# A change to a kernel

A Trainium2 kernel in raw Bass. Each change is traced through the code before it is run; then its result is given, and at the end why.

## The inputs

From the reference program:

~~~python
D_MODEL = 1024
BATCH = 1
SEQ = 512
DEPTH = 1
ROPE_THETA = 500000.0
EPS = 1e-6
Q_BLOCK = 128
NEG = -1e30
MLA_HEADS = 8
MLA_NOPE = 64
MLA_ROPE = 32
MLA_QK = MLA_NOPE + MLA_ROPE
MLA_V = 64
MLA_Q_LORA = 768
MLA_KV_LORA = 256
NSA_HEADS = 8
NSA_KV_GROUPS = 2
NSA_REP = NSA_HEADS // NSA_KV_GROUPS
NSA_HEAD = 64
NSA_ROT = NSA_HEAD // 4
CMP_LEN = 32
CMP_STRIDE = 16
CMP_HIDDEN = 256
SEL_LEN = 64
SEL_TOP = 8
SEL_Q_BLOCK = 64
WINDOW = 256
N_NSA_BRANCH = 3
FORCE_BONUS = 1e4
KV_W = NSA_KV_GROUPS * NSA_HEAD
N_BRANCH = 2
D_FF = -(-8 * D_MODEL // (3 * 256)) * 256
N_MOD = 6
IN_SIZES = (MLA_Q_LORA, MLA_KV_LORA, MLA_ROPE, NSA_HEADS * NSA_HEAD,
            KV_W, KV_W, KV_W, KV_W, KV_W, KV_W,
            NSA_HEADS * N_NSA_BRANCH, D_MODEL, D_MODEL)
D_IN = sum(IN_SIZES)
DEPTH_2 = 2
HEAD_DIM = 64
N_HEADS = D_MODEL // HEAD_DIM
N_HEADS_A = N_HEADS // 4
N_HEADS_B = N_HEADS // 4
N_HEADS_C = N_HEADS - N_HEADS_A - N_HEADS_B
WIDTH_A = N_HEADS_A * HEAD_DIM
def setup_inputs(seed=0):
    out = dict(first_inputs(seed))
    for name, value in second_inputs(seed + 1).items():
        if name != "x":
            out[name + "_2"] = value
    return out
def setup_inputs(seed=0):
    import zlib
    import numpy as np
    out = dict(_drawn_inputs(seed))
    spreads = {}
    factors = {'norm1_gain': 8.0,
     'mla_q_a_gain': 8.0,
     'mla_kv_a_gain': 8.0,
     'mla_q_gain': 8.0,
     'mla_k_gain': 8.0,
     'nsa_q_gain': 8.0,
     'nsa_kc_gain': 8.0,
     'nsa_ks_gain': 8.0,
     'nsa_kw_gain': 8.0,
     'cmp_pos_k': 8.0,
     'cmp_w1_k': 3.048,
     'cmp_w2_k': 3.172,
     'cmp_pos_v': 4.097,
     'norm2_gain': 7.092,
     'g_mix_2': 2.992,
     'lambda_k1_2': 4.108,
     'lambda_q2_2': 2.84,
     'g_diff_2': 42.848,
     'g_ffn_2': 7.945,
     'conv_b_2': 15.498,
     'g_final_2': 22.924}
    for name, (base, spread) in spreads.items():
        noise = np.random.default_rng([zlib.crc32(name.encode()), seed]).standard_normal(out[name].shape)
        drawn = base * np.exp(spread * noise) if base else spread * noise
        out[name] = __import__('jax').numpy.asarray(drawn.astype(out[name].dtype))
    for name, factor in factors.items():
        out[name] = (out[name] * factor).astype(out[name].dtype)
    return out
~~~

## The kernel

This version passes the check below. Parts that the changes do not touch are left out, as marked.

~~~python
import math
from contextlib import ExitStack
import numpy as np
import concourse.bass as bass
from concourse import mybir
D_MODEL, SEQ = 1024, 512
P = 128
KD = D_MODEL // P
TT = SEQ // P
LAYERS = 2
MLA_HEADS, MLA_NOPE, MLA_ROPE, MLA_V = 8, 64, 32, 64
MLA_QK = MLA_NOPE + MLA_ROPE
Q_LORA, KV_LORA = 768, 256
HEADS, GROUPS, HD = 8, 2, 64
REP = HEADS // GROUPS
ROT = HD // 4
CMP_LEN, CMP_STRIDE, CMP_HIDDEN = 32, 16, 256
N_CMP = (SEQ - CMP_LEN) // CMP_STRIDE + 1
# ... lines 19 to 24 left out
NEG = 1e30
N_MOD = 6
TAIL = 312
# ... lines 28 to 30 left out
DIFF = 32
# ... lines 32 to 38 left out
for _name, _n in (("norm1", KD), ("norm2", KD), ("q_a", Q_LORA // P), ("kv_a", KV_LORA // P),
                  ("mix", LAYERS * KD), ("ffn", LAYERS * KD), ("final", KD), ("ada_b", N_ADA),
                  ("conv_w", LAYERS * 3 * 2 * FB), ("conv_b", LAYERS * 2 * FB)):
    COLS[_name] = sum(n for _, n in COLS.values()), _n
NCOL = sum(n for _, n in COLS.values())
ROWS = {}
for _name, _n in (("mla_q", MLA_QK), ("mla_k", MLA_QK), ("q", HD), ("kc", HD), ("ks", HD), ("kw", HD),
                  ("diff", LAYERS * HD), ("lq1", LAYERS * DIFF), ("lk1", LAYERS * DIFF),
                  ("lq2", LAYERS * DIFF), ("lk2", LAYERS * DIFF)):
    ROWS[_name] = sum(n for _, n in ROWS.values()), _n
NROW = sum(n for _, n in ROWS.values())
# ... lines 50 to 56 stand in the diff
    a = 6.28125
    b = float(np.float32(round((2 * math.pi - a) * 2 ** 20) / 2 ** 20))
    c = float(np.float32(2 * math.pi - a - b))
    return a, b, c
def build(nc, xT_d, slabs_d, ada_d, c_d, cols_d, rows_d, consts_d, strips_d, pos_d, cpos_d,
# ... lines 62 to 66 left out
    with ctx:
        def sb(name, shape, dt=f32):
            return ctx.enter_context(nc.sbuf_tensor(name, shape, dt))
        def sem(name):
            return ctx.enter_context(nc.semaphore(name))
        xT = sb("xT", [P, KD, SEQ])
        raw = sb("raw", [P, 2, SLAB])
        w_hi = sb("w_hi", [P, 2, SLAB], f32r)
        w_lo = sb("w_lo", [P, 2, SLAB], f32r)
        aux = sb("aux", [P, 2, D_MODEL])
        cols = sb("cols", [P, NCOL])
        rows = sb("rows", [P, NROW])
        consts = sb("consts", [P, NCONST])
        strip2 = sb("strip2", [P, SEQ])
        mod = sb("mod", [P, N_ADA])
        trig = sb("trig", [P, 2, TT, N_FREQ])
        ctrig = sb("ctrig", [P, 2, ROT // 2])
        posi = sb("posi", [P, 2 * TT + 1], i32)
        stats = sb("stats", [P, 256])
        small = sb("small", [P, 64])
        zero_c = sb("zero_c", [P, 2])
        negmax = sb("negmax", [P, 8])
        rowsum = sb("rowsum", [P, 4, TT])
        arena_at = -(-nc.sbuf_base // 32) * 32
        arena_size = 122880
        sb("arena", [P, arena_size // 4])
        def at(name, offset, shape, dt=f32):
            n = 4 * int(np.prod(shape[1:]))
            assert offset + n <= arena_size, (name, offset + n)
            return nc.alloc_sbuf_tensor_at(name, shape, dt, offset=arena_at + offset)
        z_tail = at("z_tail", 0, [P, TT, TAIL])
        z = at("z", 4992, [P, 4, TT, 512])
        h_hi = at("h_hi", 37760, [P, KD, SEQ], f32r)
        h_lo = at("h_lo", 54144, [P, KD, SEQ], f32r)
        cmpw = at("cmpw", 70528, [P, 2, CMP_CHUNKS, CMP_HIDDEN])
# ... lines 102 to 108 stand in the diff
        n_rope = at("n_rope", 37760, [P, 4, HEADS * TT * ROT // 2])
        n_sq2 = at("n_sq2", 66432, [P, 2, TT * GROUPS * HD])
        l_sq = at("l_sq", 41856, [P, 512])
        c_sq = at("c_sq", 58240, [P, GROUPS * HD])
        c_rope = at("c_rope", 59264, [P, 4, GROUPS * ROT // 2])
        c_stage = at("c_stage", 50048, [P, TT, 4, 2, HD])
        c_kT = at("c_kT", 58240, [P, 4, SEQ])
        flat = at("flat", 107392, [P, 2, CMP_CHUNKS, GROUPS, N_CMP])
        c_sm = at("c_sm", 50048, [P, REP, TT, 32])
        c_p = at("c_p", 62336, [P, GROUPS, REP * TT, 32])
        c_pT = at("c_pT", 54144, [P, REP * TT, P])
        otmp_n = at("otmp_n", 68480, [P, TT, HD])
        O_nsa = at("O_nsa", 103296, [P, TT, HEADS * HD])
        cmpw2 = sb("cmpw2", [P, 2, 2, HD])
        cmpp = sb("cmpp", [P, 2, CMP_CHUNKS])
# ... lines 124 to 130 stand in the diff
        kv_m = at("kv_m", 37760, [P, TT, MLA_HEADS * (MLA_NOPE + MLA_V)])
        m_sq = at("m_sq", 54144, [P, TT * MLA_HEADS * MLA_QK])
        mk_sq = at("mk_sq", 86912, [P, TT * MLA_HEADS * MLA_QK])
# ... lines 134 to 137 left out
        qT_m = at("qT_m", 70528, [P, MLA_HEADS, SEQ])
        kT_m = at("kT_m", 86912, [P, MLA_HEADS, SEQ])
# ... lines 140 to 155 left out
        a_lo = at("a_lo", 77824, [P, FB, SEQ], f32r)
        tg, tv = aux[:, 0, 0:SEQ], aux[:, 0, SEQ:2 * SEQ]
        ta, tsg = aux[:, 1, 0:SEQ], aux[:, 1, SEQ:2 * SEQ]
# ... lines 159 to 164 stand in the diff
        otmp_2 = at("otmp_2", 120832, [P, TT, HD])
        sq_2 = at("sq_2", 116736, [P, TT * 4 * HD])
        o_hi = at("o_hi", 0, [P, KD, SEQ], f32r)
        o_lo = at("o_lo", 16384, [P, KD, SEQ], f32r)
        PS = ctx.enter_context(nc.psum_tensor("PS", [P, 8, 512], f32))
        def const(name):
            a, n = CONSTS[name]
            return consts[:, a:a + n]
        def col(name, i=0, n=1):
            a = COLS[name][0]
            return cols[:, a + i:a + i + n]
        def row(name, i=0, n=None):
            a, m = ROWS[name]
# ... lines 178 to 183 stand in the diff
        rest_loaded = sem("rest_loaded")
        ada_first_loaded = [sem(f"ada_first_loaded{q}") for q in range(4)]
        cmpw_loaded = sem("cmpw_loaded")
# ... lines 187 to 207 left out
        turned = sem("turned")
        turned_act, turned_dve = sem("turned_act"), sem("turned_dve")
# ... lines 210 to 215 left out
        def _(sp):
# ... lines 217 to 219 left out
            def load_slab(slot, n):
                src = slabs_d[n] if isinstance(n, int) else slabs_d[ds(n, 1)].rearrange("o p f -> (o p) f")
                sp.dma_start(raw[:, slot, :], src).then_inc(slab_loaded[slot], 16)
            def load_ada(slot, n):
                src = ada_d[n] if isinstance(n, int) else ada_d[ds(n, 1)].rearrange("o p f -> (o p) f")
                sp.dma_start(aux[:, slot, :], src).then_inc(ada_loaded[slot], 16)
# ... lines 226 to 229 left out
            for dst, src in ((cols[:], cols_d), (consts[:], consts_d)):
                sp.dma_start(dst, src).then_inc(const_loaded, 16)
# ... lines 232 to 235 left out
            for dst, src in ((rows[:], rows_d.partition_broadcast(P)), (strip2[:], strips_d[0]),
                             (posi[:, 0:2 * TT], pos_d), (posi[0:N_CMP, TT * 2:TT * 2 + 1], cpos_d),
                             (cmpp[:], cmpp_d), (cmpw2[:], cmpw2_d)):
                sp.dma_start(dst, src).then_inc(rest_loaded, 16)
# ... lines 240 to 270 left out
        def _(pool):
# ... lines 272 to 274 left out
            def split(slot, n, nth, first=False):
                pool.wait_ge(slab_loaded[slot], 16 * nth + 16)
                if not first:
                    pool.wait_ge(slab_used, n - 1)
                nc.gpsimd.tensor_tensor(w_hi[:, slot, :], raw[:, slot, :], zero, ALU.add).then_inc(hi_done, 1)
# ... lines 280 to 288 left out
        class Place:
            def __init__(self):
                self.meets = self.slab = self.drain = self.norms = self.bank = 0
                self.tile = self.map = self.acopies = self.dcopies = 0
                self.turn = self.turn_a = self.turn_d = self.part = self.ffn = self.conv = 0
                self.x = self.free = self.pairs = 0
        def meeting(name, eng, at_):
            def meet(n=1):
                for _ in range(n):
# ... lines 298 to 302 left out
        def slab_view(t, slot, k, n):
            return t[:, slot, 0:k * n].rearrange("p (k n) -> p k n", k=k)
# ... lines 305 to 318 left out
        def key_range(job, j):
            lo = max(0, j - 2) if job["window"] else 0
            return lo, j - lo + 1
        def job(q, k, v, out, strip=None, window=False, coef=None, mode="set"):
            return dict(q=q, k=k, v=v, out=out, strip=strip, window=window, coef=coef, mode=mode)
        def sigm(h, b):
            return z_tail[:, :, TAIL_G + 3 * h + b]
# ... lines 326 to 335 stand in the diff
                        lambda kb, h=h: kv_m[:, kb, 128 * h + 64:128 * h + 128],
# ... lines 337 to 379 stand in the diff
        c_splits = turn_split(lambda tt, i: z[:, 2, tt, 128 * i:128 * i + 128] if i < 4
                              else z[:, 3, tt, 128 * (i - 4):128 * (i - 4) + 128], c_hi, c_lo, 8,
                              [col("q_a", i) for i in range(6)] + [col("kv_a", i) for i in range(2)])
        om_splits = turn_split(lambda tt, i: O_mla[:, tt, 128 * i:128 * i + 128], OmT_hi, OmT_lo, 4)
        on_splits = turn_split(lambda tt, i: O_nsa[:, tt, 128 * i:128 * i + 128], OnT_hi, OnT_lo, 4)
        o2_splits = turn_split(lambda tt, i: O2[:, tt, 128 * i:128 * i + 128], o_hi, o_lo, 8)
        @block.tensor
        def _(pe):
# ... lines 388 to 408 left out
            def slab_tokens(slot, hi, lo, k0, nk, n, banks, halves, start, stop, ready=None,
                            banks_ready=None):
                wh, wl = slab_view(w_hi, slot, nk, n), slab_view(w_lo, slot, nk, n)
                w = n // halves
# ... lines 413 to 486 left out
            def feature_slab_fill(slot, quarter, n, hi, lo, ready=None):
                pe.wait_ge(slab_split, n + 1)
                slab_features(slot, 8, 256, lambda k: hi[:, k, :], lambda k: lo[:, k, :],
                              lambda b: 2 * quarter + b, True, True, ready=ready)
            def gates():
                ready, par = part_waits(), at_.slab % 2
                for q in range(4):
                    if q >= 2:
                        pe.wait_ge(turned_dve, at_.turn_d - (2 if q == 2 else 0))
# ... lines 496 to 501 left out
            def ffn_up():
# ... lines 503 to 512 left out
                with pe.Fori(1, FB // 4) as i:
                    pair(i, 0, True)
                    pair(i, 1, True)
                pair(FB // 4, 0, True)
# ... lines 517 to 535 stand in the diff
            def attend(jobs, ring):
                tiles = map_tiles(jobs)
                g0, m0 = at_.tile, at_.map
                copies = []
                a, d = at_.acopies, at_.dcopies
                for m, j in tiles:
                    if j == TT - 1:
                        d += 1
                        copies.append((copied_dve, d))
                    else:
                        a += 1
                        copies.append((copied_act, a))
                n = len(tiles)
                for step in range(n + VALUE_LAG):
                    if step < n:
                        m, j = tiles[step]
                        lo, nb = key_range(jobs[m], j)
                        if step >= S_BANKS:
                            pe.wait_ge(scores_masked, g0 + step - S_BANKS + 1)
                        nc.tensor.matmul(PS[:, step % S_BANKS, 0:128 * nb], jobs[m]["q"][:, 128 * j:128 * j + 128],
                                         jobs[m]["k"][:, 128 * lo:128 * (lo + nb)], start=True, stop=True
# ... lines 557 to 560 left out
                    if 0 <= u < n:
                        m, j = tiles[u]
                        lo, nb = key_range(jobs[m], j)
# ... lines 564 to 571 left out
                    if 0 <= u < n:
                        m, j = tiles[u]
                        lo, nb = key_range(jobs[m], j)
# ... lines 575 to 577 left out
                        for b in range(nb):
                            last = nc.tensor.matmul(PS[:, 6 + m % O_BANKS, 64 * j:64 * j + 64],
                                                    turned_slot(ring, u, slice(128 * b, 128 * b + 128)),
                                                    jobs[m]["v"](lo + b), start=b == 0, stop=b == nb - 1)
# ... lines 582 to 597 left out
            turn(cmp_turns)
            meet()
            meet()
            for kv in (0, 1):
                for hf in (0, 1):
                    for c in range(CMP_CHUNKS):
                        nc.tensor.matmul(PS[:, hf, 0:GROUPS * N_CMP], cmpw[:, kv, c, 128 * hf:128 * hf + 128],
                                         flat[:, kv, c, :, :], start=c == 0, stop=c == CMP_CHUNKS - 1)
                meet(2)
                for g in range(GROUPS):
                    for hf in (0, 1):
# ... lines 609 to 626 stand in the diff
                if g:
                    pe.wait_ge(c_copied, 1)
                for i in range(REP * TT):
                    last = nc.tensor.transpose(PS[0:N_CMP, 1 + i // 4, 128 * (i % 4):128 * (i % 4) + 128],
                                               c_p[:, g, i, 0:N_CMP], ident)
# ... lines 632 to 634 left out
                for i in range(REP * TT):
                    last = nc.tensor.matmul(PS[:, banks_[i // 8], 64 * (i % 8):64 * (i % 8) + 64],
                                            c_pT[0:N_CMP, i, :], c_v[0:N_CMP, g, :], start=True, stop=True)
                last.then_inc(c_valued, 1)
            meet(2)
            attend(nsa_jobs, ring_n)
            meet()
            turn(c_splits, split=True)
            base = at_.turn_d - KD
            for s in range(N_QB):
                pe.wait_ge(slab_split, at_.slab + 1)
                slab_tokens(at_.slab % 2, c_hi, c_lo, 2 * s, 2, Q_LORA, 0, 2, s == 0, s == N_QB - 1,
                            ready=lambda k: pe.wait_ge(turned_dve, base + k + 1),
                            banks_ready=(lambda tt: pe.wait_ge(turned_dve, base + 2 * tt + 2)) if s == 0 else None)
# ... lines 649 to 654 left out
            turn(mla_q_turns)
            def k_turn_ready(n):
                pe.wait_ge(mla_scaled, 1)
                if n % 2:
                    pe.wait_ge(turned_dve, q_dve + n // 2 + 1)
                else:
                    pe.wait_ge(turned_act, q_act + n // 2 + 1)
            q_act, q_dve = at_.turn_a - MLA_HEADS // 2, at_.turn_d - MLA_HEADS // 2
# ... lines 663 to 673 left out
            def om_bank_ready(b):
                if b < 4:
                    pe.wait_ge(turned_dve, on_turned - 3 + b)
# ... lines 677 to 689 left out
            for layer in range(LAYERS):
                norm(t4)
                input_tokens(f_hi, f_lo, 6)
                def two_ready(n):
                    pe.wait_ge(rotated, 5 * layer + two_turn_chunk[n] + 1)
# ... lines 695 to 702 left out
                base = at_.turn_d - 8
                project(o_hi, o_lo, N_WOUT, lambda k: pe.wait_ge(turned_dve, base + k + 1),
                        lambda b: pe.wait_ge(turned_dve, base + b + 1))
# ... lines 706 to 709 left out
        def _(act):
# ... lines 711 to 734 left out
            def evacuate(dst, n_chunks):
                with act.Fori(0, n_chunks // 2) as i:
                    for par in (0, 1):
                        act.wait_ge(slab_used, 4 * i + (at_.slab + 2 * par + 2))
# ... lines 739 to 747 stand in the diff
                for n, (_, hi, lo, gain) in enumerate(items):
                    act.wait_ge(turned, at_.turn + n + 1)
                    A(hi, PS[:, (bank0 + n) % 8, :], ACT.Copy, scale=1.0 if gain is None else gain).then_inc(turned_act, 1)
                at_.turn += len(items)
            def root(v, d):
                A(v, v, ACT.Sqrt, scale=1.0 / d, bias=eps_c[0:v.shape[0]])
            def attend(jobs, ring):
# ... lines 755 to 757 left out
                for step in range(n + TURN_LAG):
                    if step < n:
                        m, j = tiles[step]
                        _, nb = key_range(jobs[m], j)
# ... lines 762 to 764 left out
                        A(probs_slot(ring, step, slice(0, 128 * nb)), masked_slot(ring, step, 128 * nb), ACT.Exp,
                          scale=-1.0,
# ... lines 767 to 769 left out
                    if u >= 0 and tiles[u][1] != TT - 1:
                        _, nb = key_range(jobs[tiles[u][0]], tiles[u][1])
# ... lines 772 to 785 left out
            A(z_tail[:], PS[:, 0:4, 0:TAIL], ACT.Copy).then_inc(banks_drained, 1)
            at_.slab += N_TAIL
            meet()
            A(z_tail[:, :, TAIL_G:TAIL_G + 24], z_tail[:, :, TAIL_G:TAIL_G + 24], ACT.Sigmoid)
            meet()
            turn(cmp_turns)
            meet()
            A(trig[:].rearrange("p c t f -> p (c t f)"), trig[:].rearrange("p c t f -> p (c t f)"), ACT.Sin)
            A(ctrig[0:N_CMP, :, :], ctrig[0:N_CMP, :, :], ACT.Sin)
            act.wait_ge(cmpw_loaded, 16)
            meet()
            for kv in (0, 1):
                if kv == 0:
                    A(n_sq[:], z[:, 0, :, :].rearrange("p t f -> p (t f)"), ACT.Square).then_inc(heads_sq, 1)
                    A(n_sq2[:, 0, :], z[:, 1, :, 256:384], ACT.Square)
                    A(n_sq2[:, 1, :], z_tail[:, :, 0:128], ACT.Square).then_inc(heads_sq, 1)
                    act.wait_ge(heads_sum, 1)
                    A(stats[:, 0:48], stats[:, 0:48], ACT.Sqrt, scale=1.0 / HD, bias=eps_c).then_inc(heads_root, 1)
                    for tt in range(TT):
                        for i, sl in enumerate((z[:, 2, tt, :], z[:, 3, tt, 0:256], z[:, 3, tt, 256:512])):
                            last = A(l_sq[:, 0:sl.shape[1]], sl, ACT.Square,
                                     accum_out=stats[:, 100 + 4 * i + tt:101 + 4 * i + tt])
                            act.drain()
                    act.drain().then_inc(latents_sq, 1)
                else:
                    act.wait_ge(latents_sum, 1)
                    root(stats[:, 100:104], Q_LORA)
                    A(stats[:, 108:112], stats[:, 108:112], ACT.Sqrt, scale=1.0 / KV_LORA, bias=eps_c
                      ).then_inc(latents_root, 1)
                meet()
                A(c_hid[:], PS[:, 0:2, 0:GROUPS * N_CMP], ACT.Silu)
                meet(2)
                A((c_v if kv else c_k)[0:N_CMP, :, :].rearrange("p g d -> p (g d)"), PS[0:N_CMP, 2, 0:GROUPS * HD],
                  ACT.Copy)
                meet()
# ... lines 821 to 827 stand in the diff
            for g in range(GROUPS):
                act.wait_ge(c_shifted, g + 1)
                A(c_p[:, g, :, 0:N_CMP], c_sm[:, :, :, 0:N_CMP].rearrange("p r t n -> p (r t) n"), ACT.Exp,
                  scale=-1.0).then_inc(c_probs, 1)
# ... lines 832 to 834 left out
                A(c_pT[0:N_CMP, :, :].rearrange("p i q -> p (i q)"),
                  PS[0:N_CMP, 1:5, :].rearrange("p b f -> p (b f)"), ACT.Copy).then_inc(c_copied, 1)
            meet(2)
            attend(nsa_jobs, ring_n)
# ... lines 839 to 841 left out
            for tt in (0, 1):
                A(q_m[:, tt, :].rearrange("p (a b) -> p a b", a=2), PS[:, 2 * tt:2 * tt + 2, 0:Q_LORA // 2], ACT.Copy)
            meet()
            A(m_sq[:], q_m[:].rearrange("p t f -> p (t f)"), ACT.Square).then_inc(mla_sq, 1)
            act.wait_ge(mla_sum, 1)
            A(stats[:, 0:32], stats[:, 0:32], ACT.Sqrt, scale=1.0 / MLA_QK, bias=eps_c).then_inc(mla_root, 1)
            act.wait_ge(slab_used, at_.slab + N_QB + N_KVB)
            for tt in range(TT):
                A(kv_m[:, tt, :].rearrange("p (a b) -> p a b", a=2), PS[:, 2 * tt:2 * tt + 2, :], ACT.Copy)
            A(k_m[:, :, :, MLA_NOPE:MLA_QK],
              z_tail[:, :, TAIL_PE:TAIL].unsqueeze(2).to_broadcast([P, TT, MLA_HEADS, MLA_ROPE]), ACT.Copy)
            act.drain()
            A(k_m[:, :, :, 0:MLA_NOPE],
              kv_m[:].rearrange("p t (h d) -> p t h d", d=MLA_NOPE + MLA_V)[:, :, :, 0:MLA_NOPE], ACT.Copy)
            act.drain()
            A(mk_sq[:], k_m[:].rearrange("p t h d -> p (t h d)"), ACT.Square).then_inc(mla_sq, 1)
            meet()
            turn(mla_q_turns)
            act.wait_ge(mla_sum, 2)
            A(stats[:, 32:64], stats[:, 32:64], ACT.Sqrt, scale=1.0 / MLA_QK, bias=eps_c).then_inc(mla_root, 1)
            turn(mla_k_turns)
# ... lines 863 to 908 left out
            for layer in range(LAYERS):
# ... lines 910 to 920 left out
                A(stats[:, 0:16], stats[:, 0:16], ACT.Sqrt, scale=1.0 / HD, bias=eps_c).then_inc(diff_root, 1)
# ... lines 922 to 927 left out
        def _(dve):
# ... lines 929 to 933 left out
            def low_part(k, t, hi, lo, shift=None):
# ... lines 935 to 938 left out
                else:
                    V.scalar_tensor_tensor(out=lo[:, k, :], in0=t[:, k, :], scalar=shift[:, k:k + 1],
                                           in1=hi[:, k, :].bitcast(f32), op0=ALU.add, op1=ALU.subtract
                                           ).then_inc(part_low, 1)
            def norm(t, hi, lo, scale, shift=None):
# ... lines 944 to 946 left out
                for k in range(KD + 1):
                    if k < KD:
                        V.scalar_tensor_tensor(out=t[:, k, :], in0=xT[:, k, :], scalar=scale[:, k:k + 1],
                                               in1=t[:, KD, :], op0=ALU.mult, op1=ALU.mult
                                               ).then_inc(part_ready, 1)
                    if hi is not None and k > 0:
                        low_part(k - 1, t, hi, lo, shift)
# ... lines 954 to 962 left out
            def residual(n, t, factor=None):
                at_.slab += n
                def use(k):
# ... lines 966 to 971 left out
                    if k in (3, 5, 7):
                        pair = k - 3
                        dve.wait_ge(sq_ready, KD * at_.norms + pair + 2)
                        V.tensor_tensor(t[:, pair + 1, :], t[:, pair + 1, :], t[:, pair, :], ALU.add
# ... lines 976 to 984 stand in the diff
                for n, (_, hi, lo, gain) in enumerate(items):
                    dve.wait_ge(turned_act, at_.turn_a + n + 1)
                    V.scalar_tensor_tensor(out=lo, in0=PS[:, (bank0 + n) % 8, :], scalar=1.0 if gain is None else gain,
                                           in1=hi.bitcast(f32), op0=ALU.mult, op1=ALU.subtract
                                           ).then_inc(turned_dve, 1)
                at_.turn += len(items)
# ... lines 991 to 997 stand in the diff
                then(V.tensor_scalar(k, k, magic, None, ALU.subtract))
                for part in two_pi_parts():
                    then(V.scalar_tensor_tensor(out=ang, in0=k, scalar=-part, in1=ang, op0=ALU.mult, op1=ALU.add))
# ... lines 1001 to 1004 left out
            def rotate(x1, x2, cosv, sinv, tmp, n):
                shape = list(x1.shape)
                c, s = (v.unsqueeze(2).to_broadcast(shape) for v in (cosv, sinv))
                a, b, e, f = (tmp[0:shape[0], i, 0:n].rearrange("p (t h f) -> p t h f", t=shape[1], h=shape[2])
# ... lines 1009 to 1015 left out
            def scale_heads(x, inv, gain, d0=0):
                shape = list(x.shape)
                then(V.tensor_tensor(x, x, inv.rearrange("p (t h) -> p t h", t=shape[1]).unsqueeze(3)
                                     .to_broadcast(shape), ALU.mult))
                part = x[:, :, :, d0:]
                then(V.tensor_tensor(part, part, gain[0:shape[0], d0:].unsqueeze(1).unsqueeze(1)
                                     .to_broadcast(list(part.shape)), ALU.mult))
            def attend(jobs, ring):
# ... lines 1024 to 1026 left out
                for step in range(n + TAKE_LAG):
                    if step < n:
                        m, j = tiles[step]
                        _, nb = key_range(jobs[m], j)
# ... lines 1031 to 1039 left out
                    if 0 <= u < n and tiles[u][1] == TT - 1:
                        _, nb = key_range(jobs[tiles[u][0]], tiles[u][1])
# ... lines 1042 to 1111 left out
            src = z[:, 1, :, 0:256].rearrange("p t (i d) -> p t i d", i=4)
# ... lines 1113 to 1117 left out
            for kv in (0, 1):
                for half in (0, 1):
                    ps_ = slice(64 * half, 64 * half + 64)
                    for g in range(GROUPS):
                        v = c_kT[ps_, 2 * kv + g, :].rearrange("p (n m two) -> p m n two", m=8, two=2)
                        for mh in (0, 1):
                            V.tensor_tensor(flat[ps_, kv, 8 * mh:8 * mh + 8, g, :], v[:, :, mh:mh + N_CMP, half],
                                            cmpp[ps_, kv, 8 * mh:8 * mh + 8].unsqueeze(2)
                                            .to_broadcast([64, 8, N_CMP]), ALU.add)
# ... lines 1127 to 1129 left out
            def norm_heads(x, a, n, gain, c, s, tmp=n_rope):
                pn = x.shape[0]
                scale_heads(x, stats[0:pn, a:a + n], row(gain))
                rotate(x[:, :, :, 0:half], x[:, :, :, half:ROT], c, s, tmp, n * half)
            for kv in (0, 1):
# ... lines 1135 to 1145 left out
                else:
# ... lines 1147 to 1150 left out
                    norm_heads(z_tail[:, :, 0:128].rearrange("p t (h d) -> p t h d", d=HD), 40, 8, "kw", cosn, sinn)
                    dve.wait_ge(latents_root, 1)
                    then(V.reciprocal(stats[:, 100:112], stats[:, 100:112]))
                    for tt in range(TT):
                        V.tensor_scalar(z[:, 2, tt, :], z[:, 2, tt, :], stats[:, 100 + tt:101 + tt], None, ALU.mult)
                        V.tensor_scalar(z[:, 3, tt, 0:256], z[:, 3, tt, 0:256], stats[:, 100 + tt:101 + tt], None,
                                        ALU.mult)
                        V.tensor_scalar(z[:, 3, tt, 256:512], z[:, 3, tt, 256:512], stats[:, 108 + tt:109 + tt],
                                        None, ALU.mult)
                meet(4)
            meet()
# ... lines 1162 to 1168 stand in the diff
                       c_rope)
            meet(3)
            sums = stats[:, 80:112].rearrange("p (g r t) -> p g r t", g=GROUPS, r=REP)
            cm = const("cmask").rearrange("p (t n) -> p t n", t=TT)
            for g in range(GROUPS):
# ... lines 1174 to 1176 left out
                sv = PS[:, 7 * g, :].rearrange("p (r t n) -> p r t n", r=REP, t=TT)[:, :, :, 0:N_CMP]
                mv = c_sm[:, :, :, 0:N_CMP]
                for r in range(REP):
# ... lines 1180 to 1184 left out
                then(V.tensor_tensor(mvf, mvf, mn.unsqueeze(2).to_broadcast([P, REP * TT, N_CMP]), ALU.subtract
                                     ).then_inc(c_shifted, 1))
            for g in range(GROUPS):
# ... lines 1188 to 1190 left out
                then(V.tensor_reduce(out=s2, in_=c_p[:, g, :, 0:N_CMP], op=ALU.add, axis=AX.X))
                then(V.reciprocal(s2, s2))
                then(V.tensor_tensor(s3, s3, const("rowvalid").unsqueeze(1).to_broadcast([P, REP, TT]), ALU.mult))
                for r in range(REP):
                    V.tensor_tensor(s3[:, r, :], s3[:, r, :], sigm(g * REP + r, 0), ALU.mult)
# ... lines 1196 to 1198 left out
                for r in range(REP):
                    h = g * REP + r
# ... lines 1201 to 1303 left out
            for layer in range(LAYERS):
# ... lines 1305 to 1307 left out
                for chunk, parts in enumerate((((0, 8, DIFF), (256, 8, DIFF)), ((256, 4, HD),), ((0, 4, HD),),
                                               ((0, 8, HD),), ((0, 8, HD),))):
                    dve.wait_ge(banks_drained, drained + chunk + 1)
# ... lines 1311 to 1360 left out
def host_arrays(a):
# ... lines 1362 to 1397 left out
    cmp_end = np.arange(N_CMP) * CMP_STRIDE + CMP_LEN - 1
    out = {
        "xT": a["x"].reshape(SEQ, KD, P).transpose(2, 1, 0),
        "slabs": np.stack(stream),
        "ada": a["ada_w"][0].T.reshape(N_ADA, P, D_MODEL),
        "c": a["c"].reshape(-1),
        "cols": np.concatenate([column(col_src[n]) for n in COLS], 1),
        "rows": np.concatenate([row_src[n].reshape(-1) for n in ROWS]),
        "consts": shape_constants(),
        "strips": mask_strips(),
        "pos": np.concatenate([column(pos), column(pos2)], 1).astype(np.int32),
        "cpos": pos[cmp_end].reshape(-1, 1).astype(np.int32),
        "cmpw": np.stack([a[n][0].reshape(CMP_CHUNKS, P, CMP_HIDDEN).transpose(1, 0, 2)
                          for n in ("cmp_w1_k", "cmp_w1_v")], 1),
        "cmpp": np.stack([a[n][0].reshape(CMP_CHUNKS, P).T for n in ("cmp_pos_k", "cmp_pos_v")], 1),
        "cmpw2": np.stack([a[n][0].reshape(2, P, HD).transpose(1, 0, 2) for n in ("cmp_w2_k", "cmp_w2_v")], 1),
    }
    return {f"{k}_dram": np.ascontiguousarray(v) for k, v in out.items()}
def mask_strips():
    dist = np.arange(P)[:, None] - (np.arange(SEQ)[None, :] - (SEQ - P))
    window = np.where((dist >= 0) & (dist < WINDOW), 0.0, NEG)
    count = (dist <= 128).astype(int) + (dist % 4 == 0) + (dist % 16 == 0)
    dilated = np.where((dist >= 0) & (count > 0), -np.log(np.maximum(count, 1)), NEG)
    return np.stack([window, dilated]).astype(np.float32)
def shape_constants():
# ... lines 1423 to 1431 stand in the diff
~~~

## The check

Each version is built for the chip and then run in the instruction-level simulator with its race detector on. The run must end, and the outputs must be finite and agree with the reference within bounds. A version can fail by a data race, a semaphore race, a deadlock, NaN or inf, wrong values, a read of memory that it has not written, or a refusal by the build. The simulator fills memory that was never written with NaN and refuses most reads of bytes that still belong to an earlier tile.

## Change 1, to the kernel above

~~~diff
--- before.py
+++ after.py
@@ -50,7 +50,7 @@
 N_FREQ = MLA_ROPE // 2 + ROT // 2
 CONSTS = {}
 for _name, _n in (("ident", P), ("mean", P), ("freq", N_FREQ), ("rowvalid", TT), ("cmask", TT * N_CMP),
-                  ("causal", SEQ)):
+                  ("causal", SEQ), ("halves", 2), ("quarters", 4)):
     CONSTS[_name] = sum(n for _, n in CONSTS.values()), _n
 NCONST = sum(n for _, n in CONSTS.values())
 def two_pi_parts():
@@ -102,7 +102,7 @@
         t1 = at("t1", 4992, [P, KD + 1, SEQ])
         crow = at("crow", 115328, [P, D_MODEL])
         ada_first = at("ada_first", 37760, [P, 2 * KD, D_MODEL])
-        qT_n = at("qT_n", 37760, [P, 4, SEQ])
+        qT_n = at("qT_n", 70528, [P, HEADS, SEQ])
         kT_n = at("kT_n", 45952, [P, 2, SEQ])
         ring_n = at("ring_n", 50048, [P, 9, SEQ])
         n_sq = at("n_sq", 50048, [P, HEADS * TT * HD])
@@ -124,7 +124,7 @@
         c_hid = sb("c_hid", [P, 2, GROUPS * N_CMP])
         c_k = sb("c_k", [P, GROUPS, HD])
         c_v = sb("c_v", [P, GROUPS, HD])
-        c_kkT = sb("c_kkT", [P, N_CMP])
+        c_kkT = at("c_kkT", 122368, [P, N_CMP])
         q_m = at("q_m", 4992, [P, TT, MLA_HEADS * MLA_QK])
         ring_m = at("ring_m", 4992, [P, 9, SEQ])
         k_m = at("k_m", 21376, [P, TT, MLA_HEADS, MLA_QK])
@@ -159,6 +159,8 @@
         z2 = at("z2", 32768, [P, 6, TT, 512])
         t4 = at("t4", 81920, [P, KD + 1, SEQ])
         T2 = at("T2", 0, [P, 16, SEQ])
+        T2a = at("T2a", 57344, [P, 8, SEQ])
+        T2b = aux[:].rearrange("p a (b s) -> p (a b) s", s=SEQ)
         ring_2 = at("ring_2", 81920, [P, 9, SEQ])
         rope_2 = at("rope_2", 81920, [P, 4, 512])
         O2 = at("O2", 100352, [P, TT, D_MODEL])
@@ -178,6 +180,7 @@
             return rows[:, a + i:a + i + (n or m)]
         ident, mean_w = const("ident"), const("mean")
         causal = const("causal")
+        halves, quarters = const("halves"), const("quarters")
         eps_c = small[:, 0:1]
         lam_c = small[:, 2:3]
         const_loaded, crow_loaded, x_loaded = sem("const_loaded"), sem("crow_loaded"), sem("x_loaded")
@@ -326,10 +329,10 @@
         nsa_jobs = []
         for r in range(REP):
             for g in range(GROUPS):
-                h, lo = g * REP + r, 64 * g
+                h = g * REP + r
                 for b, kslot, v in ((1, 0, lambda kb, g=g: z[:, 1, kb, 384 + 64 * g:448 + 64 * g]),
                                     (2, 1, lambda kb, g=g: z_tail[:, kb, TAIL_VW + 64 * g:TAIL_VW + 64 + 64 * g])):
-                    nsa_jobs.append(job(qT_n[lo:lo + 64, r, :], kT_n[lo:lo + 64, kslot, :], v,
+                    nsa_jobs.append(job(qT_n[:, 2 * r + g, :], kT_n[:, kslot, :], v,
                                         O_nsa[:, :, 64 * h:64 * h + 64], strip2[:] if b == 2 else causal,
                                         window=b == 2, coef=sigm(h, b), mode="add"))
         mla_jobs = [job(qT_m[0:MLA_QK, h, :], kT_m[0:MLA_QK, h, :],
@@ -337,43 +340,49 @@
                         O_mla[:, :, 64 * h:64 * h + 64], causal) for h in range(MLA_HEADS)]
         two_jobs = []
         for h in range(8):
-            lo = 64 * (h % 2)
-            two_jobs.append(job(T2[lo:lo + 64, 8 + h // 2, :], T2[lo:lo + 64, 12 + h // 2, :],
+            two_jobs.append(job(T2[:, h, :], T2[:, 8 + h // 2, :],
                                 lambda kb, h=h: z2[:, 5, kb, 64 * h:64 * h + 64],
                                 O2[:, :, 64 * h:64 * h + 64], strip2[:]))
         for h in range(4):
-            lo = 64 * (h % 2)
-            two_jobs.append(job(T2[lo:lo + 64, 4 + h // 2, :], T2[lo:lo + 64, 6 + h // 2, :],
+            two_jobs.append(job(T2[:, 12 + h, :], T2b[:, h // 2, :],
                                 lambda kb, h=h: z2[:, 2, kb, 256 + 64 * h:320 + 64 * h],
                                 O2[:, :, 512 + 64 * h:576 + 64 * h], causal))
         for h in range(4):
             for c in range(2):
-                at0 = (2 * h + c) % 4 * DIFF
-                two_jobs.append(job(T2[at0:at0 + DIFF, h // 2, :], T2[at0:at0 + DIFF, 2 + h // 2, :],
+                two_jobs.append(job(T2a[:, 2 * h + c, :], T2b[:, 2 + h // 2, :],
                                     lambda kb, h=h: z2[:, 1, kb, 64 * h:64 * h + 64],
                                     O2[:, :, 768 + 64 * h:832 + 64 * h], causal,
                                     coef="lam" if c else None, mode="sub" if c else "set"))
-        def nsa_turns():
-            out = [(lambda tt, r=r: z[:, 0, tt, 128 * r:128 * r + 128], P, qT_n[:, r, :], -HD ** -0.5)
-                   for r in range(REP)]
-            out.append((lambda tt: z[:, 1, tt, 256:384], P, kT_n[:, 0, :], 1.0))
-            out.append((lambda tt: z_tail[:, tt, 0:128], P, kT_n[:, 1, :], 1.0))
+        def whole(n, src, w, dst, scale):
+            return (src, w, [(dst, scale)], []) if n % 2 == 0 else (src, w, [], [(dst, scale)])
+        def apart(n, src, slots, slot0, masks):
+            parts = [(slots[:, slot0 + i, :], masks[:, i:i + 1]) for i in range(masks.shape[1])]
+            return (src, P, parts, []) if n % 2 == 0 else (src, P, [], parts)
+        def turned_counts(items):
+            out, a, d = [], 0, 0
+            for _, _, acts, dves in items:
+                a, d = a + len(acts), d + len(dves)
+                out.append((a, d))
             return out
-        cmp_turns = [(lambda tt, i=i: c_stage[:, tt, i, :, :], P, c_kT[:, i, :], 1.0) for i in range(4)]
+        nsa_turns = [apart(r, lambda tt, r=r: z[:, 0, tt, 128 * r:128 * r + 128], qT_n, 2 * r, halves)
+                     for r in range(REP)]
+        nsa_turns.append(whole(0, lambda tt: z[:, 1, tt, 256:384], P, kT_n[:, 0, :], 1.0))
+        nsa_turns.append(whole(1, lambda tt: z_tail[:, tt, 0:128], P, kT_n[:, 1, :], 1.0))
+        cmp_turns = [whole(i, lambda tt, i=i: c_stage[:, tt, i, :, :], P, c_kT[:, i, :], 1.0) for i in range(4)]
         mla_q_turns, mla_k_turns = [], []
         for h in range(MLA_HEADS):
-            mla_q_turns.append((lambda tt, h=h: q_m[:, tt, MLA_QK * h:MLA_QK * h + MLA_QK], MLA_QK,
-                              qT_m[0:MLA_QK, h, :], -MLA_QK ** -0.5))
-            mla_k_turns.append((lambda tt, h=h: k_m[:, tt, h, :], MLA_QK, kT_m[0:MLA_QK, h, :], 1.0))
-        two_turns, two_turn_chunk = [], []
-        for slot, (chunk, at0, n, scale) in zip(
-                (0, 2, 4, 6, 8, 12),
-                ((0, 0, 2, -DIFF ** -0.5), (0, 256, 2, 1.0), (1, 256, 2, -HD ** -0.5), (2, 0, 2, 1.0),
-                 (3, 0, 4, -HD ** -0.5), (4, 0, 4, 1.0))):
-            for i in range(n):
-                two_turns.append((lambda tt, c=chunk, a=at0 + 128 * i: z2[:, c, tt, a:a + 128], P,
-                                  T2[:, slot + i, :], scale))
-                two_turn_chunk.append(chunk)
+            mla_q_turns.append(whole(h, lambda tt, h=h: q_m[:, tt, MLA_QK * h:MLA_QK * h + MLA_QK], MLA_QK,
+                                     qT_m[0:MLA_QK, h, :], -MLA_QK ** -0.5))
+            mla_k_turns.append(whole(h, lambda tt, h=h: k_m[:, tt, h, :], MLA_QK, kT_m[0:MLA_QK, h, :], 1.0))
+        def two_src(chunk, at0):
+            return lambda tt: z2[:, chunk, tt, at0:at0 + 128]
+        two_turns = [apart(i, two_src(3, 128 * i), T2, 2 * i, halves) for i in range(4)]
+        two_turns += [whole(i, two_src(4, 128 * i), P, T2[:, 8 + i, :], 1.0) for i in range(4)]
+        two_turns += [apart(i, two_src(1, 256 + 128 * i), T2, 12 + 2 * i, halves) for i in range(2)]
+        two_turns += [whole(i, two_src(2, 128 * i), P, T2b[:, i, :], 1.0) for i in range(2)]
+        two_turns += [apart(i, two_src(0, 128 * i), T2a, 4 * i, quarters) for i in range(2)]
+        two_turns += [whole(i, two_src(0, 256 + 128 * i), P, T2b[:, 2 + i, :], 1.0) for i in range(2)]
+        two_turn_chunk = [3] * 4 + [4] * 4 + [1] * 2 + [2] * 2 + [0] * 4
         def turn_split(src, hi, lo, n, gains=None):
             return [(lambda tt, i=i: src(tt, i), hi[:, i, :], lo[:, i, :], gains[i] if gains else None)
                     for i in range(n)]
@@ -517,19 +526,26 @@
                 at_.slab += N_UP
                 at_.ffn += FB
             def turn(items, split=False, bank0=0, ready=None):
+                counts = None if split else turned_counts(items)
                 for n, it in enumerate(items):
                     src, w = it[0], (P if split else it[1])
                     if ready:
                         ready(n)
-                    if n >= 8:
+                    if n >= 8 and split:
                         pe.wait_ge(turned_dve if n % 2 else turned_act,
                                    (at_.turn_d if n % 2 else at_.turn_a) + (n - 8) // 2 + 1)
+                    elif n >= 8:
+                        _, _, acts, dves = items[n - 8]
+                        if acts:
+                            pe.wait_ge(turned_act, at_.turn_a + counts[n - 8][0])
+                        if dves:
+                            pe.wait_ge(turned_dve, at_.turn_d + counts[n - 8][1])
                     for tt in range(TT):
                         last = nc.tensor.transpose(PS[0:w, (bank0 + n) % 8, 128 * tt:128 * tt + 128], src(tt), ident)
                     last.then_inc(turned, 1)
                 at_.turn += len(items)
-                at_.turn_a += len(items) if split else (len(items) + 1) // 2
-                at_.turn_d += len(items) if split else len(items) // 2
+                at_.turn_a += len(items) if split else counts[-1][0]
+                at_.turn_d += len(items) if split else counts[-1][1]
             def release_clock(n):
                 for _ in range(n):
                     nc.tensor.matmul(PS[:, 7, :], ident, causal, start=True, stop=True)
@@ -609,18 +625,17 @@
                         nc.tensor.matmul(PS[0:N_CMP, 2, HD * g:HD * g + HD], c_hid[:, hf, N_CMP * g:N_CMP * g + N_CMP],
                                          cmpw2[:, kv, hf, :], start=hf == 0, stop=hf == 1)
                 meet(2)
-            turn(nsa_turns())
+            turn(nsa_turns)
             meet(4)
             nc.tensor.transpose(PS[:, 7, 0:N_CMP], c_k[0:N_CMP, :, :].rearrange("p g d -> p (g d)"),
                                 ident[0:N_CMP, 0:N_CMP])
             meet(2)
             for g in range(GROUPS):
-                lo = 64 * g
                 for i in range(REP * TT):
                     r, tt = divmod(i, TT)
                     last = nc.tensor.matmul(PS[:, 7 * g, 32 * i:32 * i + N_CMP],
-                                            qT_n[lo:lo + 64, r, 128 * tt:128 * tt + 128],
-                                            c_kkT[lo:lo + 64, :], start=True, stop=True)
+                                            qT_n[:, 2 * r + g, 128 * tt:128 * tt + 128],
+                                            c_kkT[:], start=True, stop=True)
                 last.then_inc(c_scored, 1)
             for g in range(GROUPS):
                 pe.wait_ge(c_probs, g + 1)
@@ -739,9 +754,10 @@
                         A(dst(2 * i + par), PS[:, 4 * par:4 * par + 4, :], ACT.Copy).then_inc(banks_drained, 1)
                 at_.slab += 2 * n_chunks
             def turn(items):
-                for n, (_, w, dst, scale) in enumerate(items):
-                    if n % 2 == 0:
+                for n, (_, w, acts, _) in enumerate(items):
+                    if acts:
                         act.wait_ge(turned, at_.turn + n + 1)
+                    for dst, scale in acts:
                         A(dst, PS[0:w, n % 8, :], ACT.Copy, scale=scale).then_inc(turned_act, 1)
                 at_.turn += len(items)
             def turn_split_high(items, bank0=0):
@@ -821,7 +837,7 @@
             A(c_sq[0:N_CMP, :], c_k[0:N_CMP, :, :].rearrange("p g d -> p (g d)"), ACT.Square)
             meet(2)
             root(stats[0:N_CMP, 48:50], HD)
-            turn(nsa_turns())
+            turn(nsa_turns)
             meet(3)
             A(c_kkT[:], PS[:, 7, 0:N_CMP], ACT.Copy)
             meet()
@@ -976,9 +992,10 @@
                                         ).then_inc(pair_ready, 1)
                 banks(use)
             def turn(items):
-                for n, (_, w, dst, scale) in enumerate(items):
-                    if n % 2:
+                for n, (_, w, _, dves) in enumerate(items):
+                    if dves:
                         dve.wait_ge(turned, at_.turn + n + 1)
+                    for dst, scale in dves:
                         V.tensor_scalar(dst, PS[0:w, n % 8, :], scale, None, ALU.mult).then_inc(turned_dve, 1)
                 at_.turn += len(items)
             def turn_split_low(items, bank0=0):
@@ -991,7 +1008,7 @@
                 at_.turn_a += len(items)
             def turn_counted(items):
                 turn(items)
-                at_.turn_a += (len(items) + 1) // 2
+                at_.turn_a += turned_counts(items)[-1][0]
             def reduce_angles(ang, k, cosv, sinv):
                 magic = 1.5 * 2.0 ** 23
                 then(V.tensor_scalar(k, ang, 1.0 / (2 * math.pi), magic, ALU.mult, ALU.add))
@@ -1162,7 +1179,7 @@
             V.tensor_reduce(out=stats[0:N_CMP, 48:50], in_=c_sq[0:N_CMP, :].rearrange("p (a d) -> p a d", d=HD),
                             op=ALU.add, axis=AX.X)
             meet()
-            turn_counted(nsa_turns())
+            turn_counted(nsa_turns)
             meet()
             then(V.reciprocal(stats[0:N_CMP, 48:50], stats[0:N_CMP, 48:50]))
             norm_heads(c_k[0:N_CMP, :, :].unsqueeze(1), 48, 2, "kc", ctrig[0:N_CMP, 0:1, :], ctrig[0:N_CMP, 1:2, :],
@@ -1423,9 +1440,12 @@
     token = np.arange(SEQ).reshape(TT, P).T
     ends = np.arange(N_CMP) * CMP_STRIDE + CMP_LEN - 1
     dist = np.arange(P)[:, None] - (np.arange(SEQ)[None, :] - (SEQ - P))
+    row = np.arange(P)[:, None]
     freq = np.concatenate([THETA ** (-np.arange(0, MLA_ROPE, 2) / MLA_ROPE), THETA ** (-np.arange(0, ROT, 2) / ROT)])
     parts = {"ident": np.eye(P), "mean": np.full((P, P), 1.0 / D_MODEL),
              "freq": np.broadcast_to(freq, (P, N_FREQ)), "rowvalid": token >= ends[0],
              "cmask": np.where(ends <= token[:, :, None], 0.0, NEG).reshape(P, -1),
-             "causal": np.where(dist >= 0, 0.0, NEG)}
+             "causal": np.where(dist >= 0, 0.0, NEG),
+             "halves": np.where(row // HD == np.arange(2), -HD ** -0.5, 0.0),
+             "quarters": np.where(row // DIFF == np.arange(4), -DIFF ** -0.5, 0.0)}
     return np.concatenate([np.asarray(parts[n], np.float32) for n in CONSTS], 1)
~~~

### Trace

1. The hunks in order.
   - CONSTS gains halves (2) and quarters (4); `consts` grows 24 bytes per partition.
   - qT_n moves from 37760 to 70528 and has 8 slots.
   - c_kkT moves into the arena at 122368.
   - T2a is added at 57344, and T2b as a view of `aux`.
   - nsa_jobs and two_jobs take whole 128-row operands.
   - Turn items become (src, w, acts, dves), with `whole`, `apart` and `turned_counts`.
   - PE `turn` changes its bank-reuse waits and counters.
   - Compressed scores use masked q slots.
   - ACT and DVE `turn` loop over several destinations; `turn_counted` uses the new counts.
   - The host adds two mask blocks.

2. Constants. halves is `np.where(row // HD == np.arange(2), -HD ** -0.5, 0.0)`, shape [128,2]; quarters is [128,4]. Host concatenation goes by `for n in CONSTS`, so order and width match. They arrive with `consts[:]` by the const_loaded DMA. `ident`, which PE reads for each transpose, is in that same tensor, and ACT/DVE read a mask only after `wait_ge(turned, ...)`, which PE raises after using ident. Space: c_kkT frees 124 bytes outside the arena and consts adds 24, so there is no growth. Closed.

3. qT_n bytes: 8*512*4 = 16384, so 70528..86912. What overlaps? cmpw is 2*16*256*4 = 32768, 70528..103296, and qT_n lands on it. cmpw's printed readers are the compress matmuls `cmpw[:, kv, c, ...]` on PE, before `turn(nsa_turns)`. The first qT_n write follows `wait_ge(turned, at_.turn + n + 1)`, raised by a later PE transpose. The Trainium skill's TensorE page says matmuls complete in program order, so those reads are over. The cmpw DMA has landed (`act.wait_ge(cmpw_loaded, 16)`, then a meet).
   Neighbours: n_sq2 ends at 66432+4096 = 70528; ring_n ends at 68480; otmp_n ends at 69504; O_nsa starts at 103296. qT_m is 70528..86912 too, but mla_q_turns write it after a turned increment that PE issues after nsa attend. Lines 134 to 137 are left out, so c_hi/c_lo offsets are unseen, but c_splits also come after attend. No live overlap appears.

4. c_kkT: 122368 + 124 = 122492, under 122880. Printed arena neighbours: flat ends at 115328, crow at 119424, O_nsa at 111488; otmp_2 ends at 121856; a_lo (ending 122880 if FB is 22) belongs to the FFN phase. ACT writes all of it by `A(c_kkT[:], PS[:, 7, 0:N_CMP], ACT.Copy)`, a meet follows, then PE reads `c_kkT[:]`. All 128 rows are written. Closed.

5. NSA values. Item r transposes z columns 128r..128r+127, group 0 in rows 0..63 and group 1 in rows 64..127. `apart` writes slot 2r with halves[:,0] and slot 2r+1 with halves[:,1]. A job reads slot 2r+g: r=0,g=1 gives slot 1, rows 64..127 scaled by -1/8 and rows 0..63 zero. kT_n and c_kkT carry both groups stacked and finite, so a 128-row contraction equals the former 64-row one. All 8 slots are written by r=0..3. Last trip r=3 fills slots 6 and 7.

6. Operand legality. ACT: `A(dst, PS[0:w, n % 8, :], ACT.Copy, scale=scale)` with a [128,1] scale; turn_split_high already passes `gain` columns in the same form, and the ScalarE page permits per-partition pointer scales. DVE: `V.tensor_scalar(dst, PS..., scale, None, ALU.mult)` has one tensor input in PSUM and a pointer scalar in SBUF, fp32 throughout. Both write SBUF at partition 0. Legal.

7. Turn counters, PE side. nsa_turns: items 0..3 give acts 2,0,2,0 and dves 0,2,0,2; items 4, 5 give one each. Cumulative total is (5,5), and no item reaches n=8. cmp_turns give (2,2), mla lists (4,4), so `q_act = at_.turn_a - MLA_HEADS // 2` remains right.
   two_turns, cumulative (a,d): n=0 (2,0), 1 (2,2), 2 (4,2), 3 (4,4), 4 (5,4), 5 (5,5), 6 (6,5), 7 (6,6), 8 (8,6), 9 (8,8), 10 (9,8), 11 (9,9), 12 (13,9), 13 (13,13), 14 (14,13), 15 (14,14). Item 8 reuses bank 0 and waits turned_act +2, which is both copies of item 0. Item 9 waits turned_dve +2; item 12 waits turned_act +5; item 15 waits turned_dve +6. Each wait covers every reader of the bank. ACT and DVE increment in list order on their own queues, so the counts are unambiguous.

8. Does DVE's at_.turn_a follow? `turn_counted` adds `turned_counts(items)[-1][0]`, for two_turns 14 instead of 8. The call for two_turns is in left-out lines; the printed helper yields the right value where it is used. PE's `base = at_.turn_d - 8` follows o2_splits, so it takes the updated count.

9. T2a: 8*512*4 = 16384, 57344..73728. z2 chunk c starts at 32768+8192c: chunk 3 is 57344..65536 and chunk 4 is 65536..73728. T2a covers both exactly. Is that a clobber? They are read by items 0..7, and T2a is first written by items 12 (ACT) and 13 (DVE), after turned +13 and +14. In-order PE completion places all chunk 3 and 4 transposes before that. Their DVE rotation is finished because items wait `rotated, 5 * layer + two_turn_chunk[n] + 1`, i.e. 4 then 5. Values come from chunks 5, 2 and 1, outside T2a. In layer 1, evacuation into those chunks follows PE projections issued after layer 0's attend. Closed.

10. T2b is aux as four slots of 512: (a b) merges with uniform stride, so the view is legal. Slots 0, 1 come from chunk 2 and slots 2, 3 from chunk 0 columns 256.., each written before reading. aux's other uses are the ada stream and FFN temporaries tg, tv, ta, tsg. FFN of a layer needs the projection after attend, and the next layer's turns need norm and input matmuls after FFN. The ada stream's full schedule is left out; its product mod feeds the first block.

11. two_jobs mapping. Dilated h=7: q slot 7, k slot 11, from items 3 and 7. Causal h=3: q slot 15 (item 9, 12+2*1+1), k T2b[1]. Difference h=3,c=1: q T2a[7] (item 13, slot 4+3), k T2b[3]; quarter 3 selects rows 96..127, matching (2h+c)%4. Scales are -DIFF^-0.5 and -HD^-0.5, as before. All correct.

12. Could the new order deadlock? Item 0 now waits rotated +4 rather than +1. DVE's rotation loop waits `banks_drained, drained + chunk + 1`, not turned, and PE issues the input projection before the turns. Bank drain before item 0 sits in left-out two_ready lines; the old order used bank 0 with only rotated +1, so its need does not grow: +4 waits longer. No cycle is visible.

13. Weighing: masks, counts and placements agree. The riskiest new access is T2a over z2 chunks 3 and 4, closed by `act.wait_ge(turned, at_.turn + n + 1)` and its DVE twin at items 12 and 13. The remaining risk is in left-out lines: the attend wait after two_turns and hidden arena tenants. The forecast is a pass.

Verdict before the run: it passes the check (chance of passing: 86 in 100).

### Result

The version passed the check.

## Why change 1 passed

A near version failed with a data race:

~~~text
PsumBankConflict: PSUM bank conflict (core 0): DVE READ(PS) and the earlier Activation READ(PS) both use PSUM bank 0, partitions 0-31, and nothing orders them: the earlier instruction is Activation instruction #55 and engine DVE is only synchronized with Activation instructions through #53.
Prior Instruction I-9335 : ACT Activation wait:S[turned]>=5 out=[dt.float32@qT_n_57_set:[[4096, 128], [1, 512]]] in=[dt.float32@PS_set:[[4096, 128], [1, 512]], 0, dt.float32@consts_set+920:[[926, 128], [1, 1]], 0] func=ActivationFunctionType.Copy  update:S[turned_act]++1
[cut]
~~~

From that version to this one:

~~~diff
--- before.py
+++ after.py
@@ -356,7 +356,7 @@
         def whole(n, src, w, dst, scale):
             return (src, w, [(dst, scale)], []) if n % 2 == 0 else (src, w, [], [(dst, scale)])
-        def apart(src, slots, slot0, masks):
+        def apart(n, src, slots, slot0, masks):
             parts = [(slots[:, slot0 + i, :], masks[:, i:i + 1]) for i in range(masks.shape[1])]
-            return src, P, parts[0::2], parts[1::2]
+            return (src, P, parts, []) if n % 2 == 0 else (src, P, [], parts)
         def turned_counts(items):
             out, a, d = [], 0, 0
@@ -365,5 +365,5 @@
                 out.append((a, d))
             return out
-        nsa_turns = [apart(lambda tt, r=r: z[:, 0, tt, 128 * r:128 * r + 128], qT_n, 2 * r, halves)
+        nsa_turns = [apart(r, lambda tt, r=r: z[:, 0, tt, 128 * r:128 * r + 128], qT_n, 2 * r, halves)
                      for r in range(REP)]
         nsa_turns.append(whole(0, lambda tt: z[:, 1, tt, 256:384], P, kT_n[:, 0, :], 1.0))
@@ -377,9 +377,9 @@
         def two_src(chunk, at0):
             return lambda tt: z2[:, chunk, tt, at0:at0 + 128]
-        two_turns = [apart(two_src(3, 128 * i), T2, 2 * i, halves) for i in range(4)]
+        two_turns = [apart(i, two_src(3, 128 * i), T2, 2 * i, halves) for i in range(4)]
         two_turns += [whole(i, two_src(4, 128 * i), P, T2[:, 8 + i, :], 1.0) for i in range(4)]
-        two_turns += [apart(two_src(1, 256 + 128 * i), T2, 12 + 2 * i, halves) for i in range(2)]
+        two_turns += [apart(i, two_src(1, 256 + 128 * i), T2, 12 + 2 * i, halves) for i in range(2)]
         two_turns += [whole(i, two_src(2, 128 * i), P, T2b[:, i, :], 1.0) for i in range(2)]
-        two_turns += [apart(two_src(0, 128 * i), T2a, 4 * i, quarters) for i in range(2)]
+        two_turns += [apart(i, two_src(0, 128 * i), T2a, 4 * i, quarters) for i in range(2)]
         two_turns += [whole(i, two_src(0, 256 + 128 * i), P, T2b[:, 2 + i, :], 1.0) for i in range(2)]
         two_turn_chunk = [3] * 4 + [4] * 4 + [1] * 2 + [2] * 2 + [0] * 4
~~~

The easiest break is inside one split item. Its masked copies all read the same PSUM bank, `PS[0:w, n % 8, :]`, and ACT and DVE each wait only on `turned`, so nothing orders one engine's copies against the other's.

`return (src, P, parts, []) if n % 2 == 0 else (src, P, [], parts)` keeps it right: each item's copies all go to one engine. Neighbouring items use different banks, and PE reuses a bank eight items later only after waiting for the copies counted in `counts[n - 8]`.

The near version used `parts[0::2], parts[1::2]`. Its message fits item 0 of `nsa_turns`: `turned>=5` follows the four `cmp_turns`, and the earlier ACT read takes bank 0 and writes qT_n, scaled from consts+920, the first column of `halves` (row of 926, minus the 6 new columns). The later DVE read of bank 0 is likely the second half's copy.

The rule is stated by the message, and the Trainium skill's PSUM page agrees: two engines must not access one bank and quadrant together, reads against reads included.

The trace in hindsight. The forecast was right. Step 7 decided it: nsa_turns gives "acts 2,0,2,0 and dves 0,2,0,2", so no item has copies on both engines; recounted, the totals (5,5) and (14,14) hold. The trace used this only for counters and bank reuse by PE, and never asked whether ACT and DVE could read one bank in the same item. Steps 3, 8, 10 and 12 rested partly on left-out lines (c_hi/c_lo offsets, the two_turns call, the ada schedule, the bank drain); the pass settles these doubts for the simulator's check only, and the chip is not run.

To carry over. When one PSUM transpose result gets several masked copies, check that all copies of an item run on one engine, or are ordered by a semaphore, because two engines even reading one bank and quadrant together conflict.
